# A change to a kernel

A Trainium2 kernel in raw Bass. Each change is traced through the code before it is run; then its result is given, and at the end why.

## The inputs

From the reference program:

~~~python
D_MODEL = 1024
BATCH = 1
SEQ = 1024
DEPTH = 1
CHUNK = 64
Q_BLOCK = 128
HEAD_DIM = 64
A_HEADS = 4
A_VDIM = 2 * HEAD_DIM
B_HEADS = 8
B_LEFT_CHUNKS = 8
B_BAND = (B_LEFT_CHUNKS + 1) * CHUNK
B_REL_CLIP = 128
C_HEADS = 8
T5_BUCKETS = 32
T5_MAX_DIST = 2048
N_BRANCH = 3
A_QK_W = A_HEADS * 2 * HEAD_DIM
A_V_W = A_HEADS * A_VDIM
B_W = B_HEADS * HEAD_DIM
C_W = C_HEADS * HEAD_DIM
IN_WIDTH = 2 * A_QK_W + A_V_W + 3 * B_W + 3 * C_W + C_HEADS + N_BRANCH * D_MODEL
D_FF = -(-8 * D_MODEL // (3 * 256)) * 256
RMS_EPS = 1e-6
NEG_INF = -1e30
kernel_name = "hybrid_gated_diff_band_forget_block"
_drawn_inputs = setup_inputs
def setup_inputs(seed: int = 0) -> dict:
    key = jax.random.key(seed)
    ks = jax.random.split(key, 20)
    f32 = jnp.float32
    nrm = lambda k, shape, s: jax.random.normal(k, shape, f32) * s
    return {
        "x": nrm(ks[0], (BATCH, SEQ, D_MODEL), 1.0),
        "norm_mix_g": 1.0 + nrm(ks[1], (DEPTH, D_MODEL), 0.05),
        "w_in": nrm(ks[2], (DEPTH, D_MODEL, IN_WIDTH), D_MODEL ** -0.5),
        "b_forget": jax.random.uniform(ks[3], (DEPTH, C_HEADS), f32, 2.0, 6.0),
        "diff_lambda": nrm(ks[4], (DEPTH, 4, HEAD_DIM), 0.1),
        "diff_subln_g": 1.0 + nrm(ks[5], (DEPTH, A_VDIM), 0.05),
        "t5_table": nrm(ks[6], (T5_BUCKETS, A_HEADS), 0.5),
        "b_rel_table": nrm(ks[7], (DEPTH, B_REL_CLIP + CHUNK, B_HEADS), 0.5),
        "w_br_a": nrm(ks[8], (DEPTH, A_V_W, D_MODEL), A_V_W ** -0.5),
        "w_br_b": nrm(ks[9], (DEPTH, B_W, D_MODEL), B_W ** -0.5),
        "w_br_c": nrm(ks[10], (DEPTH, C_W, D_MODEL), C_W ** -0.5),
        "w_out": nrm(ks[11], (DEPTH, D_MODEL, D_MODEL), D_MODEL ** -0.5),
        "norm_ffn_g": 1.0 + nrm(ks[12], (DEPTH, D_MODEL), 0.05),
        "w_gate_up": nrm(ks[13], (DEPTH, D_MODEL, 2 * D_FF), D_MODEL ** -0.5),
        "w_down": nrm(ks[14], (DEPTH, D_FF, D_MODEL), D_FF ** -0.5),
        "final_norm_g": 1.0 + nrm(ks[15], (D_MODEL,), 0.05),
    }
def setup_inputs(seed=0):
    import zlib
    import numpy as np
    out = dict(_drawn_inputs(seed))
    spreads = {}
    factors = {'diff_lambda': 50.801}
    for name, (base, spread) in spreads.items():
        noise = np.random.default_rng([zlib.crc32(name.encode()), seed]).standard_normal(out[name].shape)
        drawn = base * np.exp(spread * noise) if base else spread * noise
        out[name] = __import__('jax').numpy.asarray(drawn.astype(out[name].dtype))
    for name, factor in factors.items():
        out[name] = (out[name] * factor).astype(out[name].dtype)
    return out
~~~

## The kernel

This version passes the check below. Parts that the changes do not touch are left out, as marked.

~~~python
import math
from contextlib import ExitStack
import numpy as np
import concourse.bass as bass
from concourse import mybir
F32 = mybir.dt.float32
F32R = mybir.dt.float32r
ALU = mybir.AluOpType
ACT = mybir.ActivationFunctionType
AX = mybir.AxisListType
P = 128
D = 1024
T = 1024
KT = D // P
TT = T // P
HALF = 512
CHUNK = 64
HD = 64
A_HEADS, B_HEADS, C_HEADS = 4, 8, 8
BR_W = 512
# ... lines 21 to 37 left out
A_SPAN = T
B_SPAN = BAND_TILES * P
A_VEC = A_SPAN + P - 1
B_VEC = B_SPAN + P - 1
# ... lines 42 to 57 left out
PIECE_K = 2
GROUP_PIECES = KT // PIECE_K
# ... lines 60 to 78 left out
    unit = UPB * b + du + 2 * it
# ... lines 80 to 82 left out
    return dict(unit=unit, local=local, step=STEPS * unit, chunks=chunks, turns=turns,
                banks=chunks + V_CHUNKS * unit)
def build(nc, x, norm_mix_g, w_in, b_forget, diff_lambda, diff_subln_g, t5_table, b_rel_table,
          w_br_a, w_br_b, w_br_c, w_out, norm_ffn_g, w_gate_up, w_down, final_norm_g,
          t5_onehot, rel_onehot, out):
    scratch = dict(
        bias_a=nc.dram_tensor("bias_a_scratch", (A_HEADS, P, A_VEC), F32, kind="Internal").ap(),
        bias_b=nc.dram_tensor("bias_b_scratch", (B_HEADS, P, B_VEC), F32, kind="Internal").ap(),
        neg_c=nc.dram_tensor("neg_c_scratch", (C_HEADS, T), F32, kind="Internal").ap(),
# ... lines 92 to 94 left out
    w_in_k = w_in[0].rearrange("(k p) n -> p k n", p=P)
    with ExitStack() as whole:
        sb = lambda name, shape, dt=F32: whole.enter_context(nc.sbuf_tensor(name, shape, dt))
        keep = dict(
            h_hi=sb("h_hi", [P, KT, T], F32R), h_lo=sb("h_lo", [P, KT, T], F32R),
            ident=sb("ident", [P, P]), ident_r=sb("ident_r", [P, P], F32R),
            causal_r=sb("causal_r", [P, P], F32R),
            c_col=sb("c_col", [P, TT * C_HEADS]), neg_lam=sb("neg_lam", [P, 1]),
            gain_mix=sb("gain_mix", [P, KT]), gain_sub=sb("gain_sub", [P, 1]),
            gain_ffn=sb("gain_ffn", [P, KT]),
            w_raw=sb("w_raw", [P, 2, KT, P]),
            w_hi=sb("w_hi", [P, 2, KT, P], F32R), w_lo=sb("w_lo", [P, 2, KT, P], F32R),
        )
        ps = whole.enter_context(nc.psum_tensor("ps", [P, 8 * HALF], F32))
# ... lines 109 to 111 left out
        with ExitStack() as late:
            merged = late.enter_context(nc.sbuf_tensor("merged", [P, KT * T], F32))
            keep["act_hi"] = late.enter_context(nc.sbuf_tensor("act_hi", [P, BR_K, T], F32R))
            keep["act_lo"] = late.enter_context(nc.sbuf_tensor("act_lo", [P, BR_K, T], F32R))
            block_merge(nc, ps, keep, scratch, merged, w_in_k, (w_br_a, w_br_b, w_br_c), w_out)
            block_ffn(nc, ps, keep, merged, x_tiles, w_out, w_gate_up, w_down, final_norm_g, out)
def bank(ps, n, width=HALF, rows=P):
    return ps[0:rows, n * HALF:n * HALF + width]
def three_passes(nc, out, w_hi, w_lo, x_hi, x_lo, first, last):
    nc.tensor.matmul(out, w_hi, x_hi, start=first, stop=False)
    nc.tensor.matmul(out, w_hi, x_lo, start=False, stop=False)
    return nc.tensor.matmul(out, w_lo, x_hi, start=False, stop=last)
def block_norm(nc, ps, keep, scratch, x_tiles, norm_mix_g, w_in_k, b_forget, diff_lambda, diff_subln_g,
               t5_table, b_rel_table, norm_ffn_g, t5_onehot, rel_onehot):
    h_hi, h_lo, ident = keep["h_hi"], keep["h_lo"], keep["ident"]
    with ExitStack() as ctx:
        sb = lambda name, shape, dt=F32: ctx.enter_context(nc.sbuf_tensor(name, shape, dt))
        sem = lambda name: ctx.enter_context(nc.semaphore(name))
        x_all = sb("x_all", [P, TT, D])
        junk = sb("square_out", [P, 2, D])
        ssq, mean, root, inv, tmp = (sb(n, [P, TT]) for n in ("ssq", "mean", "root", "inv", "newton"))
        rstd = sb("rstd", [P, TT])
        wf, wf_hi, wf_lo = sb("wf", [P, KT, 8]), sb("wf_hi", [P, KT, 8], F32R), sb("wf_lo", [P, KT, 8], F32R)
        bf = sb("bf", [C_HEADS, 1])
        lam_in, lam_prod, lam_dot = sb("lam_in", [P, 4 * HD]), sb("lam_prod", [P, 2, HD]), sb("lam_dot", [P, 2])
        lam_exp = sb("lam_exp", [P, 2])
        mask = sb("mask", [P, P])
        t5, t5_hot, t5_vec = sb("t5", [T5_BUCKETS, A_HEADS]), sb("t5_hot", [T5_BUCKETS, A_VEC]), sb("t5_vec", [A_HEADS, A_VEC])
        rel = sb("rel", [P, 2, B_HEADS])
        rel_hot, rel_vec = sb("rel_hot", [P, 2, B_VEC]), sb("rel_vec", [B_HEADS, B_VEC])
# ... lines 142 to 147 stand in the diff
        scaled, turned, h_hi_done, h_lo_done = sem("x_scaled"), sem("x_turned"), sem("h_hi_done"), sem("h_lo_done")
        made, consts = sem("pool_made"), sem("consts_done")
        vec_ready, vec_out, bias_stored = sem("bias_vec_ready"), sem("bias_vec_out"), sem("bias_stored")
        wf_split, wf_high = sem("wf_split"), sem("wf_high")
        logit, z_done, na_done, ex_done, lg_done, lf_done, cum_done = (sem(n) for n in
# ... lines 153 to 159 left out
        def _(sp):
            sp.dma_start(t5[:, :], t5_table).then_inc(tables_loaded, 16)
            sp.dma_start(t5_hot[:, :], t5_onehot).then_inc(tables_loaded, 16)
            sp.dma_start(rel[:, 0, :], b_rel_table[0][0:P, :]).then_inc(tables_loaded, 16)
            sp.dma_start(rel[0:REL_ROWS - P, 1, :], b_rel_table[0][P:REL_ROWS, :]).then_inc(tables_loaded, 16)
            sp.dma_start(rel_hot[:, 0, :], rel_onehot[0:P, :]).then_inc(tables_loaded, 16)
# ... lines 166 to 171 stand in the diff
            sp.wait_ge(neg_done, 1)
            sp.dma_start(scratch["neg_c"], ncum[:, :]).then_inc(c_stored, 16)
            sp.wait_ge(c_stored, 16)
            sp.wait_ge(bias_stored, 32)
        @block.gpsimd
        def _(pool):
            nc.gpsimd.memset(ident[:, :], 0.0).then_inc(made, 1)
            nc.gpsimd.memset(mask[:, :], 0.0).then_inc(made, 1)
            nc.gpsimd.memset(ones[:, :], 1.0).then_inc(made, 1)
            pool.wait_ge(made, 3)
            nc.gpsimd.affine_select(out=ident[:, :], in_=ident[:, :], compare_op=ALU.not_equal, fill=1.0,
# ... lines 183 to 188 stand in the diff
                act.dma_start(keep["gain_mix"][:, :], norm_mix_g[0].rearrange("(k p) -> p k", p=P)).then_inc(small_loaded, 16)
                act.dma_start(keep["gain_ffn"][:, :], norm_ffn_g[0].rearrange("(k p) -> p k", p=P)).then_inc(small_loaded, 16)
                act.dma_start(keep["gain_sub"][:, :], diff_subln_g[0].rearrange("(p a) -> p a", a=1)).then_inc(small_loaded, 16)
                act.dma_start(wf[:, :, :], w_in_k[:, :, FORGET_COL:FORGET_COL + C_HEADS]).then_inc(small_loaded, 16)
                act.dma_start(bf[:, :], b_forget[0].rearrange("(p a) -> p a", a=1)).then_inc(small_loaded, 16)
# ... lines 194 to 213 stand in the diff
                act.wait_ge(logit, half + 1)
                nc.scalar.activation(z[:, half * HALF:(half + 1) * HALF], bank(ps, 4 + half, rows=C_HEADS), ACT.Identity,
                                     bias=bf[:, :]).then_inc(z_done, 1)
# ... lines 217 to 221 left out
        def _(dve):
# ... lines 223 to 227 left out
            for n, (lo, hi) in enumerate(a_cuts):
                dve.wait_ge(vec_ready, n + 1)
                nc.vector.tensor_copy(t5_vec[:, lo:hi], bank(ps, n, hi - lo, A_HEADS)).then_inc(vec_out, 1)
            for n, (lo, hi) in enumerate(b_cuts):
                dve.wait_ge(vec_ready, len(a_cuts) + n + 1)
                nc.vector.tensor_copy(rel_vec[:, lo:hi], bank(ps, 4 + n, hi - lo, B_HEADS)).then_inc(vec_out, 1)
            dve.wait_ge(wf_high, 1)
            nc.vector.tensor_tensor(wf_lo[:, :, :], wf[:, :, :], wf_hi[:, :, :].bitcast(F32), ALU.subtract).then_inc(wf_split, 1)
            dve.wait_ge(small_loaded, 96)
            for j in range(2):
                nc.vector.tensor_tensor_reduce(
                    out=lam_prod[:, j, :], in0=lam_in[:, 2 * j * HD:(2 * j + 1) * HD],
                    in1=lam_in[:, (2 * j + 1) * HD:(2 * j + 2) * HD], scale=1.0, scalar=0.0,
                    op0=ALU.mult, op1=ALU.add, accum_out=lam_dot[:, j:j + 1]).then_inc(lam_dots, 1)
            dve.wait_ge(made, 5)
            nc.vector.tensor_copy(keep["ident_r"][:, :], ident[:, :]).then_inc(consts, 1)
            nc.vector.tensor_copy(keep["causal_r"][:, :], mask[:, :]).then_inc(consts, 1)
            link(nc.vector.tensor_scalar(keep["gain_sub"][:, :], keep["gain_sub"][:, :], 1.0 - LAM_INIT, None, ALU.mult))
            for half in range(2):
                c = slice(4 * half, 4 * half + 4)
                dve.wait_ge(squared, 4 * half + 4)
                nc.vector.tensor_scalar(mean[:, c], ssq[:, c], 1.0 / D, EPS, ALU.mult, ALU.add).then_inc(mean_done, 1)
                dve.wait_ge(mean_done, half + 1)
                dve.wait_ge(root_done, half + 1)
# ... lines 252 to 263 stand in the diff
            dve.wait_ge(z_done, 2)
            nc.vector.scalar_tensor_tensor(out=na[:, :], in0=z[:, :], scalar=-1.0, in1=z[:, :], op0=ALU.mult, op1=ALU.min).then_inc(na_done, 1)
            dve.wait_ge(lg_done, 1)
            nc.vector.scalar_tensor_tensor(out=lf[:, :], in0=z[:, :], scalar=0.0, in1=lg[:, :], op0=ALU.min, op1=ALU.subtract).then_inc(lf_done, 1)
            dve.wait_ge(lf_done, 1)
            nc.vector.tensor_tensor_scan(cum[:, :], ones[:, :], lf[:, :], 0.0, ALU.mult, ALU.add).then_inc(cum_done, 1)
            dve.wait_ge(cum_done, 1)
            nc.vector.tensor_scalar(ncum[:, :], cum[:, :], -1.0, None, ALU.mult).then_inc(neg_done, 1)
            dve.wait_ge(c_turned, 1)
            nc.vector.tensor_copy(keep["c_col"][:, :], bank(ps, 6, TT * C_HEADS)).then_inc(c_out, 1)
        @block.tensor
        def _(pe):
            pe.wait_ge(tables_loaded, 96)
            for n, (lo, hi) in enumerate(a_cuts):
                nc.tensor.matmul(bank(ps, n, hi - lo, A_HEADS), t5[:, :], t5_hot[:, lo:hi], start=True, stop=True).then_inc(vec_ready, 1)
            for n, (lo, hi) in enumerate(b_cuts):
                nc.tensor.matmul(bank(ps, 4 + n, hi - lo, B_HEADS), rel[:, 0, :], rel_hot[:, 0, lo:hi], start=True, stop=False)
                nc.tensor.matmul(bank(ps, 4 + n, hi - lo, B_HEADS), rel[0:REL_ROWS - P, 1, :], rel_hot[0:REL_ROWS - P, 1, lo:hi],
# ... lines 282 to 304 stand in the diff
                                           cum[:, i * P:(i + 1) * P], ident[0:C_HEADS, 0:C_HEADS])
            last.then_inc(c_turned, 1)
def newton_rstd(nc, link, rstd, mean, root, inv, tmp):
    link(nc.vector.reciprocal(inv, root))
    link(nc.vector.tensor_tensor(tmp, inv, inv, ALU.mult))
    link(nc.vector.tensor_tensor(tmp, tmp, mean, ALU.mult))
    link(nc.vector.tensor_scalar(tmp, tmp, -0.5, 1.5, ALU.mult, ALU.add))
    link(nc.vector.tensor_tensor(rstd, inv, tmp, ALU.mult))
def block_attention(nc, ps, keep, scratch, w_in_k, w_br_b):
    h_hi, h_lo, ident = keep["h_hi"], keep["h_lo"], keep["ident"]
    with ExitStack() as ctx:
        sb = lambda name, shape, dt=F32: ctx.enter_context(nc.sbuf_tensor(name, shape, dt))
        sem = lambda name: ctx.enter_context(nc.semaphore(name))
        q_st = sb("q_stack", [P, 2, 2, T], F32R)
        k_st = sb("k_stack", [P, 2, 4, T], F32R)
        v_st = sb("v_split", [P, 2, TT, 2 * P], F32R)
        v_fm = sb("v_feature_major", [P, T])
        probs = sb("probs", [P, 4, T])
        bias = sb("bias", [P, 2, 2, T])
        pt_hi, pt_lo = sb("probs_t_hi", [P, 4, HALF], F32R), sb("probs_t_lo", [P, 4, HALF], F32R)
        w_raw, w_hi, w_lo = keep["w_raw"], keep["w_hi"], keep["w_lo"]
        heads = sb("heads_out", [P, 2, TT, P])
# ... lines 327 to 329 left out
        w_loaded = [sem("w_loaded0"), sem("w_loaded1")]
        w_hi_done, w_split = sem("w_hi_done"), sem("w_split")
        proj_ready, proj_hi, proj_out = sem("proj_ready"), sem("proj_hi"), sem("proj_out")
# ... lines 333 to 337 left out
        probs_ready, rinv_ready, ratio_ready, mixed = sem("probs_ready"), sem("rinv_ready"), sem("ratio_ready"), sem("maps_mixed")
        turned, turned_hi, turned_out = sem("chunk_turned"), sem("chunk_hi"), sem("chunk_out")
        pv_chunk, o_low_ready, o_out = sem("pv_chunk"), sem("o_low_ready"), sem("o_out")
# ... lines 341 to 347 stand in the diff
        @block.sync
        def _(sp):
            def load_slab(w):
# ... lines 351 to 358 stand in the diff
                dst = bias[:, unit % 2, :, :]
                if b == 0:
                    src = bass.AP(scratch["bias_a"].tensor, u * P * A_VEC + P - 1, [[A_VEC - 1, P], [0, 2], [1, A_SPAN]])
                elif b == 1:
                    dst = bias[:, unit % 2, :, T - B_SPAN:T]
                    src = bass.AP(scratch["bias_b"].tensor, 2 * u * P * B_VEC + P - 1,
                                  [[B_VEC - 1, P], [P * B_VEC, 2], [1, B_SPAN]])
                else:
                    src = bass.AP(scratch["neg_c"].tensor, 2 * u * T, [[0, P], [T, 2], [1, T]])
                sp.dma_start(dst, src).then_inc(bias_loaded[unit % 2], 16)
            def shift_k(unit):
                sp.wait_ge(proj_out, 6 * unit + 2)
                buf = k_st[:, unit % 2, :, :].bitcast(F32)
                sp.dma_start(buf[HD:P, 0:2, :], buf[0:HD, 0:2, :]).then_inc(k_shifted, 16)
                sp.dma_start(buf[0:HD, 2:4, :], buf[HD:P, 2:4, :]).then_inc(k_shifted, 16)
            def store_heads(unit):
                b, u = divmod(unit, UPB)
                sp.wait_ge(o_out, counts(b, 0, u)["turns"] + UNIT_TURNS[b])
# ... lines 377 to 386 stand in the diff
                if unit >= 1:
                    store_heads(unit - 1)
                if unit >= 2:
                    sp.wait_ge(heads_stored, 16 * (unit - 1))
                    sp.sem_inc(heads_free, 1)
                if unit + 1 < UNITS:
                    load_slab(3 * unit + 4)
                    load_bias(unit + 1)
                    shift_k(unit + 1)
                    load_slab(3 * unit + 5)
                if unit + 2 < UNITS:
                    load_slab(3 * unit + 6)
            sp.wait_ge(w_split, LAST_SLAB)
            sp.dma_start(w_raw[:, 0, :, :], w_in_k[:, :, GATE_COL + D:GATE_COL + D + P]).then_inc(w_loaded[0], 16)
            sp.wait_ge(w_split, LAST_SLAB + 1)
            sp.dma_start(w_raw[:, 1, 0:BR_K, :], w_br_b[0].rearrange("(k p) n -> p k n", p=P)[:, :, 0:P]).then_inc(w_loaded[1], 16)
# ... lines 403 to 405 left out
        def _(pool):
# ... lines 407 to 415 left out
                pool.wait_ge(bias_masked, unit + 1)
            def split_lo(w, end=KT):
                pool.wait_ge(w_hi_done, w + 1)
# ... lines 419 to 426 stand in the diff
            for unit in range(UNITS):
                if unit < UNITS - 1:
                    split_lo(3 * unit + 4)
                    mask(unit + 1)
                    split_lo(3 * unit + 5)
                    if unit < UNITS - 2:
                        split_lo(3 * unit + 6)
            split_lo(LAST_SLAB + 1)
            split_lo(LAST_SLAB + 2, BR_K)
        @block.scalar
        def _(act):
            def split_hi(w, slot, pair):
# ... lines 439 to 454 stand in the diff
                    dst = v_st[:, par, 4 * lc:4 * lc + 4, 0:P]
                    src = turn_bank[lc % 2].rearrange("p (t f) -> p t f", t=4)
                else:
                    dst = v_st[:, par, 4 * lc:4 * lc + 4, :].rearrange("p t (m x f) -> p t m x f", m=2, x=2)[:, :, :, 0, :]
                    src = turn_bank[lc % 2].rearrange("p (t m f) -> p t m f", t=4, m=2)
                nc.scalar.activation(dst, src, ACT.Copy).then_inc(turned_hi, 1)
            def exp(b, c, s):
                i, m = divmod(s, 2)
# ... lines 463 to 467 left out
                nc.scalar.activation(probs[:, s % 4, 0:n], probs[:, s % 4, 0:n], ACT.Exp, scale=-1.0,
                                     bias=(shift if b == 2 else neg_max)[:, s % 4:s % 4 + 1],
                                     accum_out=rowsum[:, s % 4:s % 4 + 1]).then_inc(probs_ready, 1)
            def chunks_hi(b, c, s):
                done = chunks_through(b, s - 1)
                for j, size in enumerate(chunks_of(b, s // 2)):
                    lc = done + j
                    act.wait_ge(turned, c["banks"] + (V_CHUNKS + lc + 1))
                    if lc >= 4:
                        act.wait_ge(pv_chunk, c["chunks"] + (lc - 3))
                    nc.scalar.activation(pt_hi[:, lc % 4, 0:size * P], turn_bank[lc % 2][:, 0:size * P], ACT.Copy).then_inc(turned_hi, 1)
            def o_low_part(b, c, s):
                turn = turns_of(b).index(s)
                width, col = (P, 2 * (s // 2 % 2)) if b == 0 else (HD, s % 4)
                act.wait_ge(pv_chunk, c["chunks"] + chunks_through(b, s))
                act.wait_ge(rinv_ready, c["turns"] + (turn + 1))
                nc.scalar.activation(o_low[:, turn % 2, 0:width], pv_bank[:, width:2 * width], ACT.Copy,
                                     scale=rinv[:, col:col + 1]).then_inc(o_low_ready, 1)
            def unit_body(b, it, du, project=True, split_next=True):
# ... lines 487 to 493 left out
                for s in range(STEPS + 2):
# ... lines 495 to 502 left out
                    if project and s in SPLIT_AT[b] and (SPLIT_AT[b][s] < 3 or split_next):
                        j = SPLIT_AT[b][s]
# ... lines 505 to 518 stand in the diff
                with act.Fori(0, UPB // 2) as it:
                    unit_body(b, it, 0)
                    unit_body(b, it, 1)
# ... lines 522 to 524 left out
            act.wait_ge(proj_ready, 6 * UNITS)
            for slot, end in enumerate((KT, BR_K)):
                act.wait_ge(w_loaded[slot], 8 * LAST_SLAB + 24)
                nc.scalar.activation(w_hi[:, slot, 0:end, :], w_raw[:, slot, 0:end, :], ACT.Copy).then_inc(w_hi_done, 1)
            unit_body(2, 1, 1, project=False)
# ... lines 530 to 550 stand in the diff
                dve.wait_ge(turned_hi, c["banks"] + (lc + 1))
                if b == 0:
                    hi, lo = (v_st[:, par, 4 * lc:4 * lc + 4, x * P:(x + 1) * P] for x in range(2))
                    src = turn_bank[lc % 2].rearrange("p (t f) -> p t f", t=4)
                else:
                    both = v_st[:, par, 4 * lc:4 * lc + 4, :].rearrange("p t (m x f) -> p t m x f", m=2, x=2)
                    hi, lo = (both[:, :, :, x, :] for x in range(2))
                    src = turn_bank[lc % 2].rearrange("p (t m f) -> p t m f", t=4, m=2)
                nc.vector.tensor_tensor(lo, src, hi.bitcast(F32), ALU.subtract).then_inc(turned_out, 1)
            def read_scores(b, c, s):
                i, m = divmod(s, 2)
                n = tiles_of(b, i)[1] * P
                col = slice(s % 4, s % 4 + 1)
                dve.wait_ge(scores_ready, c["step"] + (s + 1))
                if s >= 4:
                    dve.wait_ge(turned, c["banks"] + (V_CHUNKS + chunks_through(b, s - 4 if b else s - 3)))
                if b < 2:
                    dve.sem_inc(scores_seen, 1)
                window = bias[:, c["par"], m, 0:n] if b == 2 else bias[:, c["par"], m, T - n:T]
                nc.vector.tensor_tensor_reduce(out=probs[:, s % 4, 0:n], in0=scores[m][:, 0:n], in1=window, scale=-1.0,
                                               scalar=3.0e38, op0=ALU.add, op1=ALU.min,
                                               accum_out=neg_max[:, col]).then_inc(scores_read, 1)
                if b == 2:
                    h = 2 * c["local"] + m
                    c_q = keep["c_col"][:, i * C_HEADS + h:i * C_HEADS + h + 1]
                    dve.wait_ge(scores_read, c["step"] + (s + 1))
                    nc.vector.tensor_scalar(shift[:, col], neg_max[:, col], c_q, c_q, ALU.subtract, ALU.add).then_inc(shift_ready, 1)
            def chunks_low(b, c, s):
                done = chunks_through(b, s - 1)
                for j, size in enumerate(chunks_of(b, s // 2)):
                    lc = done + j
                    dve.wait_ge(turned_hi, c["banks"] + (V_CHUNKS + lc + 1))
                    nc.vector.tensor_tensor(pt_lo[:, lc % 4, 0:size * P], turn_bank[lc % 2][:, 0:size * P],
                                            pt_hi[:, lc % 4, 0:size * P].bitcast(F32), ALU.subtract).then_inc(turned_out, 1)
# ... lines 585 to 587 left out
            def mix_maps(c, i):
# ... lines 589 to 593 left out
                nc.vector.tensor_scalar(ratio[:, i % 2:i % 2 + 1], rowsum[:, q:q + 1], rinv[:, q + 1:q + 2],
                                        keep["neg_lam"][:, :], ALU.mult, ALU.mult).then_inc(ratio_ready, 1)
                dve.wait_ge(ratio_ready, c["turns"] + (i + 1))
                nc.vector.scalar_tensor_tensor(out=probs[:, q, 0:n], in0=probs[:, q + 1, 0:n], scalar=ratio[:, i % 2:i % 2 + 1],
                                               in1=probs[:, q, 0:n], op0=ALU.mult, op1=ALU.add).then_inc(mixed, 1)
            def o_out_part(b, c, s):
# ... lines 600 to 606 left out
                nc.vector.scalar_tensor_tensor(out=heads[:, c["par"], i, at:at + width], in0=pv_bank[:, 0:width],
                                               scalar=rinv[:, col:col + 1], in1=o_low[:, turn % 2, 0:width],
                                               op0=ALU.mult, op1=ALU.add).then_inc(o_out, 1)
# ... lines 610 to 646 left out
        def _(pe):
            def piece(unit, n, slot):
                g, part = divmod(n, GROUP_PIECES)
                j = g // 2
# ... lines 651 to 660 stand in the diff
            def score(b, c, s):
                i, m = divmod(s, 2)
                par = c["par"]
                first, n = tiles_of(b, i)
                if s == 0:
                    pe.wait_ge(proj_out, 6 * c["unit"] + 4)
# ... lines 667 to 669 left out
                q = q_st[:, par, m, i * P:(i + 1) * P]
                for at in range(0, n * P, HALF):
                    w = min(HALF, n * P - at)
                    keys = slice(first * P + at, first * P + at + w)
                    diagonal = b == 2 and at + w == n * P
                    dst = scores[m][:, at:at + w]
                    nc.tensor.matmul(dst, q, k_st[:, par, 2 * m, keys], start=True, stop=False)
                    last = nc.tensor.matmul(dst, q, k_st[:, par, 2 * m + 1, keys], start=False, stop=not diagonal)
# ... lines 678 to 681 left out
            def turn_v(c):
                pe.wait_ge(proj_out, 6 * c["unit"] + 6)
                for lc in range(V_CHUNKS):
                    for j in range(4):
                        last = nc.tensor.transpose(turn_bank[lc % 2][:, j * P:(j + 1) * P],
                                                   v_fm[:, (4 * lc + j) * P:(4 * lc + j + 1) * P], ident[:, :])
                    last.then_inc(turned, 1)
            def turn_probs(b, c, s):
                done = chunks_through(b, s - 1)
                i = s // 2
                if b == 0:
                    pe.wait_ge(mixed, c["turns"] + (i + 1))
                    src = probs[:, 2 * (i % 2), :]
                else:
                    pe.wait_ge(probs_ready, c["step"] + (s + 1))
                    src = probs[:, s % 4, :]
                tile = 0
                for j, size in enumerate(chunks_of(b, i)):
# ... lines 700 to 705 left out
                    last.then_inc(turned, 1)
            def times_v(b, c, s):
# ... lines 708 to 715 left out
                for j, size in enumerate(chunks_of(b, i)):
                    lc = done + j
                    pe.wait_ge(turned_out, c["banks"] + (V_CHUNKS + lc + 1))
                    for x in range(size):
                        v = v_st[:, c["par"], first + tile, at:at + width]
                        nc.tensor.matmul(pv_bank[:, 0:width], pt_hi[:, lc % 4, x * P:(x + 1) * P], v,
                                         start=tile == 0, stop=False)
                        last = nc.tensor.matmul(pv_bank[:, 0:width], pt_lo[:, lc % 4, x * P:(x + 1) * P], v,
# ... lines 724 to 726 left out
            def unit_body(b, it, du, project=True):
# ... lines 728 to 730 left out
                def next_pieces(n):
                    if project:
                        for _ in range(n):
                            slab = done[0] // (2 * GROUP_PIECES)
# ... lines 735 to 741 left out
                for s in range(STEPS + 1):
                    if s + 2 < STEPS:
                        score(b, c, s + 2)
                    if s in turns:
                        turn_probs(b, c, s)
# ... lines 747 to 753 stand in the diff
                    unit_body(b, it, 0)
                    unit_body(b, it, 1)
            unit_body(2, 0, 0)
# ... lines 757 to 759 left out
def block_merge(nc, ps, keep, scratch, merged, w_in_k, w_br, w_out):
    h_hi, h_lo, ident = keep["h_hi"], keep["h_lo"], keep["ident"]
    with ExitStack() as ctx:
        sb = lambda name, shape, dt=F32: ctx.enter_context(nc.sbuf_tensor(name, shape, dt))
        sem = lambda name: ctx.enter_context(nc.semaphore(name))
        o_in = sb("heads_in", [P, TT, BR_W])
        o_hi = [sb("o_hi", [P, BR_K, T], F32R), keep["act_hi"]]
        o_lo = [sb("o_lo", [P, BR_K, T], F32R), keep["act_lo"]]
        g_raw, g_hi, g_lo = (keep[n][:, 0, :, :] for n in ("w_raw", "w_hi", "w_lo"))
        b_raw, b_hi, b_lo = (keep[n][:, 1, 0:BR_K, :] for n in ("w_raw", "w_hi", "w_lo"))
        sig, prod = sb("gate_sigmoid", [P, 2, HALF]), sb("gated", [P, 2, HALF])
        o_tile = sb("heads_tile", [P, BR_W])
        sq = sb("sub_square", [P, TT * P])
        ssq, mean, root, inv, tmp, rstd = (sb("sub_" + n, [P, TT * A_HEADS]) for n in ("ssq", "mean", "root", "inv", "tmp", "rstd"))
        o_loaded = [sem(f"o_loaded{t}") for t in range(TT)]
        g_loaded, g_high, g_split = sem("gate_w_loaded"), sem("gate_w_hi"), sem("gate_w_split")
        b_loaded, b_high, b_split = sem("branch_w_loaded"), sem("branch_w_hi"), sem("branch_w_split")
        squared, ssq_done, mean_done, root_done = sem("sub_squared"), sem("sub_ssq"), sem("sub_mean"), sem("sub_root")
# ... lines 778 to 780 left out
        staged, turned, o_hi_done, o_lo_done = sem("heads_staged"), sem("o_turned"), sem("o_hi_done"), sem("o_lo_done")
        gate_ready, branch_ready = sem("gate_ready"), sem("branch_ready")
        sig_done, gated, summed = sem("sig_done"), sem("gated_done"), sem("merge_summed")
        ORDER = (1, 2, 0)
# ... lines 785 to 798 left out
        def _(sp):
            def load_heads(b, t):
                sp.dma_start(o_in[:, t, :], scratch["heads"][ORDER[b]][t * P:(t + 1) * P, :]).then_inc(o_loaded[t], 16)
            for b in range(N_BRANCH):
                br = w_br[ORDER[b]][0].rearrange("(k p) n -> p k n", p=P)
                def slabs(nt, q):
                    if isinstance(q, int) and q == 0:
                        sp.sem_inc(g_loaded, 16)
                        sp.sem_inc(b_loaded, 16)
                        for t in range(TT):
                            load_heads(0, t)
                    else:
# ... lines 811 to 813 left out
                        sp.dma_start(g_raw, w_in_k[:, :, bass.ds(nt * P + (GATE_COL + ORDER[b] * D), P)]).then_inc(g_loaded, 16)
# ... lines 815 to 818 left out
                    if isinstance(nt, int) and nt == 0 and b + 1 < N_BRANCH:
                        for t in range(TT):
                            if b == 0:
                                sp.wait_ge(turned, t + 1)
# ... lines 823 to 826 left out
            for slot, used in enumerate((g_split, b_split)):
                sp.wait_ge(used, LAST + 1)
                sp.dma_start(keep["w_raw"][:, slot, :, :].rearrange("p k n -> p (k n)"), out_w[slot]).then_inc(out_loaded, 16)
        @block.scalar
        def _(act):
            def gate_hi(q):
# ... lines 833 to 835 left out
                nc.scalar.activation(g_hi, g_raw, ACT.Copy).then_inc(g_high, 1)
            def o_high(b, t):
                act.wait_ge(turned, t + (TURNS * b + 1))
                nc.scalar.activation(o_hi[b % 2][:, :, bass.ds(t * P, P)], turn_view(t), ACT.Copy,
                                     scale=keep["gain_sub"][:, :] if ORDER[b] == 0 else 1.0).then_inc(o_hi_done, 1)
# ... lines 841 to 875 left out
        def _(dve):
# ... lines 877 to 884 left out
            def o_low(b, t):
                part = o_lo[b % 2][:, :, bass.ds(t * P, P)]
# ... lines 887 to 891 left out
            def norm_heads():
# ... lines 893 to 895 left out
                for h in range(A_HEADS):
                    part = o_in[:, :, h * P:(h + 1) * P]
# ... lines 898 to 907 left out
            def stage(b, t):
# ... lines 909 to 912 left out
                src = o_in[:, bass.ds(t, 1), :].rearrange("p t f -> p (t f)")
# ... lines 914 to 961 left out
        def _(pe):
            def turn(b, t):
# ... lines 964 to 970 left out
                for k in range(BR_K):
                    src = o_tile if b else o_in[:, t, :]
                    last = nc.tensor.transpose(turn_view(t)[:, k, :], src[:, k * P:(k + 1) * P], ident[:, :])
                last.then_inc(turned, 1)
            def tile_body(b, nt, q):
# ... lines 976 to 978 left out
                for half in range(2):
                    cols = slice(half * HALF, (half + 1) * HALF)
# ... lines 981 to 992 left out
                for half in range(2):
                    cols = slice(half * HALF, (half + 1) * HALF)
# ... lines 995 to 1000 left out
def block_ffn(nc, ps, keep, merged, x_tiles, w_out, w_gate_up, w_down, final_norm_g, out):
    h_hi, h_lo, ident = keep["h_hi"], keep["h_lo"], keep["ident"]
# ... lines 1003 to 1006 left out
    with ExitStack() as ctx:
        sb = lambda name, shape, dt=F32: ctx.enter_context(nc.sbuf_tensor(name, shape, dt))
        sem = lambda name: ctx.enter_context(nc.semaphore(name))
        res = sb("residual", [P, TT, D])
        act_hi, act_lo = keep["act_hi"], keep["act_lo"]
        w_raw, gu_hi, gu_lo = (keep[n].rearrange("p s k n -> p s (k n)") for n in ("w_raw", "w_hi", "w_lo"))
# ... lines 1013 to 1015 left out
        ssq, mean, root, inv, tmp, rstd = (sb("res_" + n, [P, 2 * TT]) for n in ("ssq", "mean", "root", "inv", "tmp", "rstd"))
        normed = merged[:, 0:4 * D].rearrange("p (t d) -> p t d", t=4)
        junk = merged[:, 4 * D:6 * D].rearrange("p (t d) -> p t d", t=2)
        res_loaded = [sem(f"res_loaded{t}") for t in range(TT)]
        gain_loaded = sem("gain_loaded")
        w_loaded = [sem("wf_loaded0"), sem("wf_loaded1")]
        w_hi_done, w_split = sem("wf_hi_done"), sem("wf_split4")
        m_hi, m_lo = sem("merged_hi"), sem("merged_lo")
        down_ready, added = sem("down_ready"), sem("res_added")
        squared, mean_done, root_done, scaled, turned, h2_hi, h2_lo = (sem("res_" + n) for n in
# ... lines 1026 to 1035 left out
        w_hi = {kind: gu_hi[:, kind % 2, :] for kind in (G0, U0, G1, U1)} | {D0: down_hi[:, 0, :], D1: down_hi[:, 1, :]}
        w_lo = {kind: gu_lo[:, kind % 2, :] for kind in (G0, U0, G1, U1)} | {D0: down_lo[:, 0, :], D1: down_lo[:, 1, :]}
# ... lines 1038 to 1043 left out
        def pair_slabs(i, last=False):
# ... lines 1045 to 1058 left out
        def _(sp):
            def load(kind, i, number, slot):
# ... lines 1061 to 1064 left out
                if kind in (D0, D1):
                    src = down_w[:, bass.ds(2 * i + (kind - D0), 1), :].rearrange("p k n -> p (k n)")
                    dst = w_raw[:, slot, :]
                else:
                    col = (0 if kind in (G0, G1) else D_FF) + (P if kind in (G1, U1) else 0)
                    src = gate_w[:, :, bass.ds(2 * P * i + col, P)]
# ... lines 1071 to 1104 left out
        def _(act):
            def split_hi(slab):
                kind, i, number, raw, loads = slab
                act.wait_ge(w_loaded[raw], 16 * loads + 16)
                slot_free(act, kind, i)
                nc.scalar.activation(w_hi[kind], w_raw[:, raw, :], ACT.Copy).then_inc(w_hi_done, 1)
# ... lines 1111 to 1145 left out
            def h_high(half):
                for k in range(KT):
                    g = half * KT + k
                    act.wait_ge(turned, g + 1)
                    nc.scalar.activation(h_hi[:, k, half * HALF:(half + 1) * HALF], turn_bank(g), ACT.Copy,
                                         scale=keep["gain_ffn"][:, k:k + 1]).then_inc(h2_hi, 1)
# ... lines 1152 to 1185 left out
        def _(dve):
# ... lines 1187 to 1191 left out
            def split_lo(slab):
                kind, i, number, raw, _ = slab
                dve.wait_ge(w_hi_done, number + 1)
                nc.vector.tensor_tensor(w_lo[kind], w_raw[:, raw, :], w_hi[kind].bitcast(F32),
                                        ALU.subtract).then_inc(w_split, 1)
            def add_group(group, outputs=range(OUTS)):
                for o in outputs:
                    t, c = divmod(o, 2)
                    cols = slice(c * HALF, (c + 1) * HALF)
# ... lines 1201 to 1406 left out
~~~

## The check

Each version is built for the chip and then run in the instruction-level simulator with its race detector on. The run must end, and the outputs must be finite and agree with the reference within bounds. A version can fail by a data race, a semaphore race, a deadlock, NaN or inf, wrong values, a read of memory that it has not written, or a refusal by the build. The simulator fills memory that was never written with NaN and refuses most reads of bytes that still belong to an earlier tile.

## Change 1, to the kernel above

~~~diff
--- before.py
+++ after.py
@@ -142,6 +142,7 @@
         z, na, ex, lg, lf, ones, cum, ncum = (sb(n, [C_HEADS, T]) for n in
             ("forget_z", "forget_na", "forget_ex", "forget_ln", "forget_log", "ones", "cum", "neg_cum"))
         x_loaded = [sem(f"x_loaded{t}") for t in range(TT)]
+        slab_loaded, slab_high, slab_low = [sem("slab_loaded0"), sem("slab_loaded1")], sem("slab_hi"), sem("slab_lo")
         tables_loaded, small_loaded = sem("tables_loaded"), sem("small_loaded")
         squared, mean_done, root_done, rstd_done = sem("squared"), sem("mean_done"), sem("root_done"), sem("rstd_done")
         chain = sem("dve_chain")
@@ -166,6 +167,8 @@
             sp.dma_start(rel_hot[0:REL_ROWS - P, 1, :], rel_onehot[P:REL_ROWS, :]).then_inc(tables_loaded, 16)
             for t in range(TT):
                 sp.dma_start(x_all[:, t, :], x_tiles[:, t, :]).then_inc(x_loaded[t], 16)
+            for slot, part in enumerate((1, 0)):
+                sp.dma_start(keep["w_raw"][:, slot, :, :], w_in_k[:, :, part * BR_W:part * BR_W + P]).then_inc(slab_loaded[slot], 16)
             sp.wait_ge(vec_out, len(a_cuts) + len(b_cuts))
             sp.dma_start(scratch["bias_a"], t5_vec[:, :].unsqueeze(1).to_broadcast([A_HEADS, P, A_VEC])).then_inc(bias_stored, 16)
             sp.dma_start(scratch["bias_b"], rel_vec[:, :].unsqueeze(1).to_broadcast([B_HEADS, P, B_VEC])).then_inc(bias_stored, 16)
@@ -183,6 +186,12 @@
                                     base=0, pattern=[[-1, P]], channel_multiplier=1).then_inc(made, 1)
             nc.gpsimd.affine_select(out=mask[:, :], in_=mask[:, :], compare_op=ALU.is_ge, fill=NEG,
                                     base=0, pattern=[[-1, P]], channel_multiplier=1).then_inc(made, 1)
+            pool.wait_ge(made, 5)
+            for slot in range(2):
+                pool.wait_ge(slab_high, slot + 1)
+                nc.gpsimd.tensor_tensor(keep["w_lo"][:, slot, :, :], keep["w_raw"][:, slot, :, :],
+                                        keep["w_hi"][:, slot, :, :].bitcast(F32), ALU.subtract).then_inc(slab_low, 1)
+                pool.wait_ge(slab_low, slot + 1)
         @block.scalar
         def _(act):
             with nc.allow_non_contiguous_dma(reason="a few hundred short runs, once"):
@@ -194,20 +203,23 @@
             act.dma_start(lam_in[:, :], diff_lambda[0].rearrange("(o a) d -> o (a d)", o=1).to_broadcast([P, 4 * HD])).then_inc(small_loaded, 16)
             act.wait_ge(small_loaded, 96)
             nc.scalar.activation(wf_hi[:, :, :], wf[:, :, :], ACT.Copy).then_inc(wf_high, 1)
-            for t in range(TT):
-                act.wait_ge(x_loaded[t], 16)
-                if t >= 2:
-                    act.wait_ge(squared, t - 1)
-                nc.scalar.activation(junk[:, t % 2, :], x_all[:, t, :], ACT.Square,
-                                     accum_out=ssq[:, t:t + 1]).then_inc(squared, 1)
             for half in range(2):
+                for t in range(4 * half, 4 * half + 4):
+                    act.wait_ge(x_loaded[t], 16)
+                    if t >= 2:
+                        act.wait_ge(squared, t - 1)
+                    nc.scalar.activation(junk[:, t % 2, :], x_all[:, t, :], ACT.Square,
+                                         accum_out=ssq[:, t:t + 1]).then_inc(squared, 1)
                 act.wait_ge(mean_done, half + 1)
                 nc.scalar.activation(root[:, 4 * half:4 * half + 4], mean[:, 4 * half:4 * half + 4], ACT.Sqrt).then_inc(root_done, 1)
-                for k in range(KT):
-                    g = half * KT + k
-                    act.wait_ge(turned, g + 1)
-                    nc.scalar.activation(h_hi[:, k, half * HALF:(half + 1) * HALF], bank(ps, g % 4), ACT.Copy,
-                                         scale=keep["gain_mix"][:, k:k + 1]).then_inc(h_hi_done, 1)
+            for g in range(2 * KT):
+                half, k = divmod(g, KT)
+                act.wait_ge(turned, g + 1)
+                nc.scalar.activation(h_hi[:, k, half * HALF:(half + 1) * HALF], bank(ps, g % 4), ACT.Copy,
+                                     scale=keep["gain_mix"][:, k:k + 1]).then_inc(h_hi_done, 1)
+            for slot in range(2):
+                act.wait_ge(slab_loaded[slot], 16)
+                nc.scalar.activation(keep["w_hi"][:, slot, :, :], keep["w_raw"][:, slot, :, :], ACT.Copy).then_inc(slab_high, 1)
             act.wait_ge(lam_dots, 2)
             nc.scalar.activation(lam_exp[:, :], lam_dot[:, :], ACT.Exp).then_inc(lam_exps, 1)
             for half in range(2):
@@ -252,12 +264,12 @@
                 newton_rstd(nc, link, rstd[:, c], mean[:, c], root[:, c], inv[:, c], tmp[:, c])
                 for t in range(4 * half, 4 * half + 4):
                     nc.vector.tensor_scalar(x_all[:, t, :], x_all[:, t, :], rstd[:, t:t + 1], None, ALU.mult).then_inc(scaled, 1)
-                for k in range(KT):
-                    g = half * KT + k
-                    dve.wait_ge(h_hi_done, g + 1)
-                    part = (slice(None), k, slice(half * HALF, (half + 1) * HALF))
-                    nc.vector.scalar_tensor_tensor(out=h_lo[part], in0=bank(ps, g % 4), scalar=keep["gain_mix"][:, k:k + 1],
-                                                   in1=h_hi[part].bitcast(F32), op0=ALU.mult, op1=ALU.subtract).then_inc(h_lo_done, 1)
+            for g in range(2 * KT):
+                half, k = divmod(g, KT)
+                dve.wait_ge(h_hi_done, g + 1)
+                part = (slice(None), k, slice(half * HALF, (half + 1) * HALF))
+                nc.vector.scalar_tensor_tensor(out=h_lo[part], in0=bank(ps, g % 4), scalar=keep["gain_mix"][:, k:k + 1],
+                                               in1=h_hi[part].bitcast(F32), op0=ALU.mult, op1=ALU.subtract).then_inc(h_lo_done, 1)
             dve.wait_ge(lam_exps, 1)
             link(nc.vector.tensor_tensor(lam_dot[:, 0:1], lam_exp[:, 0:1], lam_exp[:, 1:2], ALU.subtract))
             link(nc.vector.tensor_scalar(keep["neg_lam"][:, :], lam_dot[:, 0:1], LAM_INIT, -1.0, ALU.add, ALU.mult))
@@ -282,23 +294,29 @@
                                  start=False, stop=True).then_inc(vec_ready, 1)
             pe.wait_ge(made, 5)
             pe.wait_ge(vec_out, len(a_cuts) + len(b_cuts))
-            for g in range(2 * KT):
-                half, k = divmod(g, KT)
-                pe.wait_ge(scaled, 4 * half + 4)
-                if g >= 4:
-                    pe.wait_ge(h_lo_done, g - 3)
-                for j in range(4):
-                    last = nc.tensor.transpose(bank(ps, g % 4)[:, j * P:(j + 1) * P],
-                                               x_all[:, 4 * half + j, k * P:(k + 1) * P], ident[:, :])
-                last.then_inc(turned, 1)
-            pe.wait_ge(wf_split, 1)
-            pe.wait_ge(h_lo_done, 2 * KT)
+            for half in range(2):
+                for k in range(KT):
+                    g = half * KT + k
+                    pe.wait_ge(scaled, 4 * half + 4)
+                    if g >= 4:
+                        pe.wait_ge(h_lo_done, g - 3)
+                    for j in range(4):
+                        last = nc.tensor.transpose(bank(ps, g % 4)[:, j * P:(j + 1) * P],
+                                                   x_all[:, 4 * half + j, k * P:(k + 1) * P], ident[:, :])
+                    last.then_inc(turned, 1)
+                pe.wait_ge(wf_split, 1)
+                cols = slice(half * HALF, (half + 1) * HALF)
+                for k in range(KT):
+                    pe.wait_ge(h_lo_done, half * KT + k + 1)
+                    last = three_passes(nc, bank(ps, 4 + half, rows=C_HEADS), wf_hi[:, k, :], wf_lo[:, k, :],
+                                        h_hi[:, k, cols], h_lo[:, k, cols], k == 0, k == KT - 1)
+                last.then_inc(logit, 1)
+            pe.wait_ge(slab_low, 1)
             for half in range(2):
                 cols = slice(half * HALF, (half + 1) * HALF)
                 for k in range(KT):
-                    last = three_passes(nc, bank(ps, 4 + half, rows=C_HEADS), wf_hi[:, k, :], wf_lo[:, k, :],
-                                        h_hi[:, k, cols], h_lo[:, k, cols], k == 0, k == KT - 1)
-                last.then_inc(logit, 1)
+                    three_passes(nc, bank(ps, half), keep["w_hi"][:, 0, k, :], keep["w_lo"][:, 0, k, :],
+                                 h_hi[:, k, cols], h_lo[:, k, cols], k == 0, k == KT - 1)
             pe.wait_ge(cum_done, 1)
             for i in range(TT):
                 last = nc.tensor.transpose(ps[:, 6 * HALF + i * C_HEADS:6 * HALF + (i + 1) * C_HEADS],
@@ -341,7 +359,9 @@
         heads_stored, heads_free = sem("heads_stored"), sem("heads_free")
         scores = [ps[:, m * 2 * HALF:(m + 1) * 2 * HALF] for m in range(2)]
         turn_bank = [bank(ps, 4), bank(ps, 5)]
-        proj_bank, pv_bank = bank(ps, 6), bank(ps, 7)
+        pv_bank = bank(ps, 7)
+        def proj_bank(unit, g):
+            return bank(ps, (0, 1, 2, 3, 5, 6)[g] if isinstance(unit, int) and unit == 0 else 6)
         PART = [1, 0, 2]
         LAST_SLAB = 3 * UNITS - 1
         block = ctx.enter_context(nc.Block())
@@ -351,8 +371,7 @@
                 unit, j = divmod(w, 3)
                 b, u = divmod(unit, UPB)
                 col = b * BR_COLS + PART[j] * BR_W + u * P
-                if w >= 2:
-                    sp.wait_ge(w_split, w - 1)
+                sp.wait_ge(w_split, w - 1)
                 sp.dma_start(w_raw[:, w % 2, :, :], w_in_k[:, :, col:col + P]).then_inc(w_loaded[w % 2], 16)
             def load_bias(unit):
                 b, u = divmod(unit, UPB)
@@ -377,10 +396,10 @@
                 sp.dma_start(scratch["heads"][b].rearrange("(t p) f -> p t f", p=P)[:, :, u * P:(u + 1) * P],
                              heads[:, unit % 2, :, :]).then_inc(heads_stored, 16)
             sp.sem_inc(heads_free, 2)
-            load_slab(0)
-            load_slab(1)
+            sp.sem_inc(w_loaded[0], 16)
+            sp.sem_inc(w_loaded[1], 16)
+            load_slab(2)
             load_bias(0)
-            load_slab(2)
             shift_k(0)
             load_slab(3)
             for unit in range(UNITS):
@@ -419,8 +438,7 @@
                 part = (slice(None), w % 2, slice(0, end))
                 nc.gpsimd.tensor_tensor(w_lo[part], w_raw[part], w_hi[part].bitcast(F32), ALU.subtract).then_inc(w_split, 1)
                 pool.wait_ge(w_split, w + 1)
-            split_lo(0)
-            split_lo(1)
+            pool.sem_inc(w_split, 2)
             mask(0)
             split_lo(2)
             split_lo(3)
@@ -439,16 +457,16 @@
                 act.wait_ge(w_loaded[slot], 16 * pair + 16)
                 nc.scalar.activation(w_hi[:, slot, :, :], w_raw[:, slot, :, :], ACT.Copy).then_inc(w_hi_done, 1)
             def project_out(unit, g, par):
-                cols = slice((g % 2) * HALF, (g % 2 + 1) * HALF)
+                cols, src = slice((g % 2) * HALF, (g % 2 + 1) * HALF), proj_bank(unit, g)
                 act.wait_ge(proj_ready, 6 * unit + (g + 1))
                 if g >= 4:
-                    nc.scalar.activation(v_fm[:, cols], proj_bank, ACT.Copy).then_inc(proj_out, 1)
+                    nc.scalar.activation(v_fm[:, cols], src, ACT.Copy).then_inc(proj_out, 1)
                 elif g < 2:
-                    nc.scalar.activation(k_st[0:HD, par, 0, cols], proj_bank[0:HD, :], ACT.Copy).then_inc(proj_hi, 1)
-                    nc.scalar.activation(k_st[HD:P, par, 2, cols], proj_bank[HD:P, :], ACT.Copy).then_inc(proj_hi, 1)
+                    nc.scalar.activation(k_st[0:HD, par, 0, cols], src[0:HD, :], ACT.Copy).then_inc(proj_hi, 1)
+                    nc.scalar.activation(k_st[HD:P, par, 2, cols], src[HD:P, :], ACT.Copy).then_inc(proj_hi, 1)
                 else:
-                    nc.scalar.activation(q_st[0:HD, par, 0, cols], proj_bank[0:HD, :], ACT.Copy, scale=HD ** -0.5).then_inc(proj_hi, 1)
-                    nc.scalar.activation(q_st[HD:P, par, 1, cols], proj_bank[HD:P, :], ACT.Copy, scale=HD ** -0.5).then_inc(proj_hi, 1)
+                    nc.scalar.activation(q_st[0:HD, par, 0, cols], src[0:HD, :], ACT.Copy, scale=HD ** -0.5).then_inc(proj_hi, 1)
+                    nc.scalar.activation(q_st[HD:P, par, 1, cols], src[HD:P, :], ACT.Copy, scale=HD ** -0.5).then_inc(proj_hi, 1)
             def v_hi(b, c, lc, par):
                 act.wait_ge(turned, c["banks"] + (lc + 1))
                 if b == 0:
@@ -505,14 +523,14 @@
                         odd = 3 * (du + 1) + j
                         act.wait_ge(proj_ready, 2 * (slab + (j - 1)))
                         split_hi(slab + j, odd % 2, 6 * b + 3 * it + odd // 2)
-            split_hi(0, 0, 0)
-            split_hi(1, 1, 0)
+            act.sem_inc(w_hi_done, 2)
             project_out(0, 0, 0)
             project_out(0, 1, 0)
             split_hi(2, 0, 1)
             project_out(0, 2, 0)
             project_out(0, 3, 0)
             split_hi(3, 1, 1)
+            act.wait_ge(proj_out, 4)
             project_out(0, 4, 0)
             project_out(0, 5, 0)
             for b in range(2):
@@ -530,21 +548,21 @@
         @block.vector
         def _(dve):
             def project_low(unit, g, par):
-                cols = slice((g % 2) * HALF, (g % 2 + 1) * HALF)
+                cols, src = slice((g % 2) * HALF, (g % 2 + 1) * HALF), proj_bank(unit, g)
                 if g >= 4:
                     return
                 dve.wait_ge(proj_hi, 8 * unit + (2 * g + 1))
                 if g < 2:
-                    nc.vector.tensor_tensor(k_st[0:HD, par, 1, cols], proj_bank[0:HD, :],
+                    nc.vector.tensor_tensor(k_st[0:HD, par, 1, cols], src[0:HD, :],
                                             k_st[0:HD, par, 0, cols].bitcast(F32), ALU.subtract)
                     dve.wait_ge(proj_hi, 8 * unit + (2 * g + 2))
-                    nc.vector.tensor_tensor(k_st[HD:P, par, 3, cols], proj_bank[HD:P, :],
+                    nc.vector.tensor_tensor(k_st[HD:P, par, 3, cols], src[HD:P, :],
                                             k_st[HD:P, par, 2, cols].bitcast(F32), ALU.subtract).then_inc(proj_out, 1)
                 else:
-                    nc.vector.scalar_tensor_tensor(out=q_st[HD:P, par, 0, cols], in0=proj_bank[0:HD, :], scalar=HD ** -0.5,
+                    nc.vector.scalar_tensor_tensor(out=q_st[HD:P, par, 0, cols], in0=src[0:HD, :], scalar=HD ** -0.5,
                                                    in1=q_st[0:HD, par, 0, cols].bitcast(F32), op0=ALU.mult, op1=ALU.subtract)
                     dve.wait_ge(proj_hi, 8 * unit + (2 * g + 2))
-                    nc.vector.scalar_tensor_tensor(out=q_st[0:HD, par, 1, cols], in0=proj_bank[HD:P, :], scalar=HD ** -0.5,
+                    nc.vector.scalar_tensor_tensor(out=q_st[0:HD, par, 1, cols], in0=src[HD:P, :], scalar=HD ** -0.5,
                                                    in1=q_st[HD:P, par, 1, cols].bitcast(F32), op0=ALU.mult,
                                                    op1=ALU.subtract).then_inc(proj_out, 1)
             def v_low(b, c, lc, par):
@@ -651,10 +669,10 @@
                 cols = slice((g % 2) * HALF, (g % 2 + 1) * HALF)
                 if part == 0 and g % 2 == 0:
                     pe.wait_ge(w_split, 3 * unit + (j + 1))
-                if part == 0 and not (isinstance(unit, int) and 6 * unit + g == 0):
+                if part == 0 and not (isinstance(unit, int) and unit == 0):
                     pe.wait_ge(proj_out, 6 * unit + g)
                 for k in range(PIECE_K * part, PIECE_K * (part + 1)):
-                    last = three_passes(nc, proj_bank, w_hi[:, slot, k, :], w_lo[:, slot, k, :],
+                    last = three_passes(nc, proj_bank(unit, g), w_hi[:, slot, k, :], w_lo[:, slot, k, :],
                                         h_hi[:, k, cols], h_lo[:, k, cols], k == 0, k == KT - 1)
                 if part == GROUP_PIECES - 1:
                     last.then_inc(proj_ready, 1)
@@ -747,7 +765,8 @@
                     next_pieces(PIECES_AT[b][s])
                     if s - 1 in turns:
                         times_v(b, c, s - 1)
-            for n in range(6 * GROUP_PIECES):
+            pe.sem_inc(proj_ready, 2)
+            for n in range(2 * GROUP_PIECES, 6 * GROUP_PIECES):
                 piece(0, n, (n // (2 * GROUP_PIECES)) % 2)
             for b in range(2):
                 with pe.Fori(0, UPB // 2) as it:
~~~

### Trace

1. Hunks in order.
- Norm semaphores: `slab_loaded` (two), `slab_high`, `slab_low`.
- Norm SP: two DMAs into `keep["w_raw"]` slots 0 and 1, from parts 1 and 0.
- Norm Pool: waits `made` 5, then writes `w_lo` slots 0 and 1.
- Norm ACT: squares and square roots interleaved per half, then 16 `h_hi` groups, then `w_hi` slots 0 and 1.
- Norm DVE: both halves of rstd and scaling come first, then 16 `h_lo` groups.
- Norm PE: per half, eight transposes and a logit chain into bank 4 or 5; then a K projection into banks 0 and 1.
- Attention: `proj_bank` becomes a function, with unit 0 on banks 0, 1, 2, 3, 5, 6.
- Attention SP: slabs 0 and 1 become `sem_inc`s; `load_slab(2)` precedes `load_bias(0)`.
- Attention Pool, ACT, PE: `w_split`, `w_hi_done` and `proj_ready` each get 2; ACT gains a wait `proj_out` 4.
- `project_out`, `project_low` and `piece`: new bank source; `piece` drops the unit 0 `proj_out` wait and starts at n = 8.

2. Do the interleaved norm loops deadlock? ACT half 0 squares t = 0..3, then waits `mean_done` 1. DVE waits `squared` 4 and gives it. ACT gives `root_done` 1; DVE finishes rstd and raises `scaled` to 4. ACT squares t = 4..7, where t = 4 waits `squared` 3, already reached. `mean_done` 2 and `root_done` 2 follow, then `scaled` 8. None of this needs PE, so both engines reach their g loops.

3. Group loops. PE g = 0..3 fills banks 0..3; g = 4 waits `h_lo_done` 1, and DVE g = 0 waits `h_hi_done` 1, which ACT gives after `turned` 1. In the middle, PE finishes g = 7 and the half 0 logits wait `h_lo_done` 1..8, all of which need only `turned` up to 8. Group 8 then waits `scaled` 8 and `h_lo_done` 5. The last chain waits `h_lo_done` 16, needing `turned` 16, already issued. No cycle.

4. Does the earlier scaling race with the squares? DVE writes `x_all` tiles 0..3 only after `squared` 4, and tiles 4..7 only after 8. ACT then reads tiles 4..7 while DVE scales 0..3: disjoint. `mean`, `root`, `inv`, `tmp` and `rstd` are column slices `c`, disjoint between halves. The `junk` guard remains `squared` t - 1.

5. Logit chain order: the removed `wait_ge(h_lo_done, 2 * KT)` is replaced by `half * KT + k + 1`. Each `h_lo` increment comes after DVE waited for that group's `h_hi`, so both operands are complete. `wf_split` is still awaited before the first matmul. Bank 4 was last used by `rel_vec`; `vec_out` was waited earlier. The half 1 transposes use banks 0..3, so their accumulation flags leave bank 4 alone.

6. Slab preparation. The part pair (1, 0) matches `PART = [1, 0, 2]`: slot 0 is K columns 512..639, slot 1 Q columns 0..127. ACT waits `slab_loaded[slot]` 16 before writing `w_hi`; Pool waits `slab_high` slot + 1, then subtracts into `w_lo`. The operands are all SBUF, legal for Pool, and the same form stands in `split_lo`. The two DMAs stand before SP's `vec_out` wait, so nothing blocks them. `slab_low` reaches 2, and Pool itself waits for it.

7. The new matmuls: `pe.wait_ge(slab_low, 1)` orders slot 0's `w_lo`, and transitively `w_hi`. Could banks 0 and 1 still be read by DVE for g = 12, 13? The half 1 logit chain waited `h_lo_done` 16, so no. Pool may write slot 1 meanwhile, in other bytes. Each chain is 24 matmuls of 512 columns into one bank with `start` at k = 0.

8. These matmuls carry no increment. Is their completion visible to the next block? PE next waits `cum_done`, transposes into bank 6 and increments `c_turned` on the last transpose. The Trainium skill's TensorE page states that MATMULs start and complete in program order, so `c_turned` implies banks 0 and 1 are written, and DVE waits for it. Pool's waits and `c_turned` put the slab work before the end of those engines' streams. The code of the block boundary is not printed; cross-block reuse of `keep` and `ps` already rests on it.

9. Do later norm writes destroy banks 0 and 1? After the chains PE writes only bank 6. In attention, PE's pieces for g = 2..5 go to banks 2, 3, 5, 6. `score` for m = 0 writes banks 0 and 1 after `proj_out` 4, and those four increments must be DVE's for g = 0..3 (next step). Banks 2 and 3 for m = 1 are covered by the same wait.

10. Mixed producers of `proj_out`: g < 4 increments come from DVE, g >= 4 from ACT. With separate banks PE no longer serialises them. Could ACT's g = 4 increment stand in for DVE's g = 3? The line `act.wait_ge(proj_out, 4)` precedes `project_out(0, 4, 0)`. Thus values 1..4 are DVE's, and 5, 6 are ACT's. `shift_k(0)` waiting 2 is exact.

11. Seeded counts. `w_split` 2 lets `load_slab(2)` (1) and `load_slab(3)` (2) pass; their `w_raw` slots were last read in norm. `w_hi_done` 2 plus `split_hi(2)` makes 3, which `split_lo(2)` expects. `w_loaded[0]` 16 plus the slab 2 DMA makes 32, and `split_hi(2, 0, 1)` waits 16 + 16 = 32; slab 3 on `w_loaded[1]` likewise. `proj_ready` 2 lets `project_out(0, 0)` and `(0, 1)` run; PE's g = 2 makes 3. Each seed is issued first on the engine that makes the later increments, or precedes the DMA on SP.

12. Weight overwrite. `split_hi(2)` writes `w_hi` slot 0, whose readers were norm matmuls and Pool's norm subtraction. `split_hi(3)` writes slot 1 after `project_out(0, 3)` waited `proj_ready` 4, so PE has finished slab 1. Pool follows through `w_hi_done` 4. n = 8..23 gives g = 2..5 and slots 1, 1, 0, 0, matching slabs 1 and 2.

13. Attention start-up cycle? SP: `load_slab(2)`, `load_bias(0)`, then `shift_k(0)` needing `proj_out` 2, which ACT and DVE supply from banks 0 and 1 without PE. Then slab 3 loads. Pool runs `mask(0)` after the bias, then slabs 2 and 3. ACT's `split_hi(3)` and the `proj_out` 4 wait need nothing later. DVE's opening calls are left out.

14. Bank 5 carries g = 4 and is also `turn_bank[1]`. `turn_v` waits `proj_out` 6, after ACT's read. Bank 6 for unit 1's g = 0 waits `proj_out` 6, since `6 * unit + g` = 6 and unit 1 is not the exempt unit. Loop units are expressions and get bank 6. ACT and DVE may read one bank together only in opposite halves, different quadrants.

15. No fault remains among the printed lines. The riskiest new access is attention's reading of banks 0 and 1 written in norm without an increment, which for ACT rests on the block boundary. The forecast is a pass, with residual doubt over unprinted block boundaries and DVE's opening calls.

Verdict before the run: it passes the check (chance of passing: 88 in 100).

### Result

The version passed the check.

## Why change 1 passed

A near version failed with a semaphore race:

~~~text
SemaphoreRace: PE (I-14308) waits for semaphore $149 proj_out >= 4, which can be met by DVE (I-2870) (incremented it to 1), DVE (I-2874) (incremented it to 2), DVE (I-2878) (incremented it to 3), DVE (I-2882) (incremented it to 4) and also by DVE (I-2870) (incremented it to 1), DVE (I-2874) (incremented it to 2), DVE (I-2878) (incremented it to 3), Activation (I-859) (incremented it to 5): on hardware the wait may pass after either.
~~~

From that version to this one:

~~~diff
--- before.py
+++ after.py
@@ -531,4 +531,5 @@
             project_out(0, 3, 0)
             split_hi(3, 1, 1)
+            act.wait_ge(proj_out, 4)
             project_out(0, 4, 0)
             project_out(0, 5, 0)
~~~

The weak point is `proj_out`, which has two producers in unit 0: DVE increments it for g = 0..3 and ACT for g = 4 and 5. In the kernel before the change, `pe.wait_ge(proj_out, 6 * unit + g)` kept PE from starting g = 4 until the count was 4. ACT's g = 4 copy waits for `proj_ready`, so it had to follow DVE's fourth increment. The change gives unit 0 separate banks and exempts all of unit 0 from that wait.

`act.wait_ge(proj_out, 4)` restores the order. When it is met, ACT has made no increment yet, so all four are DVE's. ACT's two then make 5 and 6.

The near version lacks only this line. Its message says PE's `proj_out >= 4` can be met by four DVE increments, or by three and Activation I-859. Among the printed PE waits, the value 4 fits `pe.wait_ge(proj_out, 6 * c["unit"] + 4)` in `score` for unit 0. The message does not quote the line, so this pairing is likely. Passed early, `score` s = 0 would not be ordered after DVE's g = 3 write to `q_st`, though it reads only columns written for g = 2.

The deciding rule comes from the message: different sets of increments must not be able to meet one wait. No chip run of either version is shown.

The trace in hindsight. The forecast was right. Step 10 decided it: it asked whether ACT's g = 4 increment could stand in for DVE's g = 3 and closed that with `act.wait_ge(proj_out, 4)`, the one line the near version lacks. Step 9 had already tied the `score` wait to those four increments. Recounted, a count in step 1 is wrong, since its "eight transposes" per half are eight groups of four transposes. Step 15 named a different access as the riskiest, the norm results in banks 0 and 1; no run shown tests that by removing its protection. Step 8 rested on an unprinted block boundary and step 13 on DVE's left-out opening calls. For the simulator, the pass settles both doubts in this version.

To carry over. When a change drops a wait that serialised two engines incrementing one semaphore, check for each remaining wait whether the later engine's increment could replace the earlier engine's, and which line now forbids it.
